# A change to a kernel

A Trainium2 kernel in raw Bass. Each change is traced through the code before it is run; then its result is given, and at the end why.

## The inputs

From the reference program:

~~~python
D_MODEL = 1024
BATCH = 1
SEQ = 128
DEPTH = 2
DEC_BATCH = 1
DEC_SEQ = 512
PAST_LEN = 128
F32 = jnp.float32
EPS = 1e-6
GRID_W = 64
N_EVEN = (DEPTH + 1) // 2
N_ODD = DEPTH // 2
MOD_CHUNKS = 6
H_A = 8
NOPE_DIM = 64
ROPE_DIM = 32
QK_DIM = NOPE_DIM + ROPE_DIM
V_DIM = 64
Q_RANK = 256
KV_RANK = 128
ROPE_BASE = 10000.0
ROPE_PAIRS_PER_AXIS = ROPE_DIM // 4
Q_BLOCK = 128
CONV_CH = D_MODEL // 2
CONV_W = 31
A_IN = Q_RANK + KV_RANK + ROPE_DIM + 2 * CONV_CH
A_OUT = H_A * V_DIM + CONV_CH
H_C = 8
DK = D_MODEL // H_C
DV = D_MODEL // H_C
SHORT_CONV = 3
CHUNK = 64
QKV_DIM = 2 * H_C * DK + H_C * DV
C_IN = QKV_DIM + H_C * DV + 4 * H_C
N_GROUPS = 4
EXPERTS_PER_GROUP = 4
N_EXPERTS = N_GROUPS * EXPERTS_PER_GROUP
TOP_K = 2
D_EXPERT = 256
kernel_name = 'hybrid_mla_conformer_deltanet_hmoe_diffusion_step'
~~~

The reference program's inputs, by name, type and shape:

~~~text
x_prompt: float32 [1, 128, 1024]
x_sample: float32 [1, 512, 1024]
cache_ckv: float32 [1, 1, 128, 128]
cache_krope: float32 [1, 1, 128, 32]
state_fwd: float32 [1, 1, 8, 128, 128]
state_bwd: float32 [1, 1, 8, 128, 128]
c: float32 [1, 1024]
c_ctx: float32 [1024]
w_mod: float32 [2, 1024, 6144]
b_mod: float32 [2, 6144]
g_norm1: float32 [2, 1024]
g_norm2: float32 [2, 1024]
a_w_in: float32 [1, 1024, 1440]
a_g_q_lat: float32 [1, 256]
a_w_uq: float32 [1, 256, 768]
a_g_qn: float32 [1, 96]
a_g_kv_lat: float32 [1, 128]
a_w_uk: float32 [1, 128, 512]
a_w_uv: float32 [1, 128, 512]
a_g_kn: float32 [1, 96]
a_conv_w: float32 [1, 31, 512]
a_conv_b: float32 [1, 512]
a_ln_g: float32 [1, 512]
a_ln_b: float32 [1, 512]
a_w_out: float32 [1, 1024, 1024]
c_w_in: float32 [1, 1024, 4128]
c_conv_w: float32 [1, 3, 3072]
c_a_log: float32 [1, 2, 8]
c_dt_bias: float32 [1, 2, 8]
c_g_onorm: float32 [1, 128]
c_w_out: float32 [1, 1024, 1024]
m_w_gr: float32 [2, 1024, 4]
m_b_gr: float32 [2, 4]
m_w_er: float32 [2, 1024, 16]
m_b_er: float32 [2, 16]
m_w_gate: float32 [2, 16, 1024, 256]
m_w_up: float32 [2, 16, 1024, 256]
m_w_down: float32 [2, 16, 256, 1024]
~~~

## The kernel

This version passes the check below. Parts that the changes do not touch are left out, as marked.

~~~python
from contextlib import ExitStack
from itertools import count
import numpy as np
import concourse.bass as bass
from concourse import mybir
F32 = mybir.dt.float32
I32 = mybir.dt.int32
ALU = mybir.AluOpType
ACT = mybir.ActivationFunctionType
AX = mybir.AxisListType
P = 128
D = 1024
KC = D // P
NT = 5
T = NT * P
SEQ, DEC = 128, 512
EPS = 1e-6
H, NOPE, ROPE, VD = 8, 64, 32, 64
QK = NOPE + ROPE
# ... lines 20 to 23 left out
UPAD = PADC + SEQ + PADC + DEC + PADC
CONV = SEQ + PADC + DEC
# ... lines 26 to 29 left out
CPAD = 1 + SEQ + 1 + DEC + 1
CV = SEQ + 1 + DEC
# ... lines 32 to 34 left out
DE = 256
# ... lines 36 to 41 left out
def const_fields():
# ... lines 43 to 46 left out
    f["tri_f"] = (r <= c)
    f["tri_b"] = (r >= c)
# ... lines 49 to 53 left out
    pos = np.arange(DEC)
# ... lines 55 to 77 left out
CONST_W = [("ident", P), ("tri_f", P), ("tri_b", P), ("ones", P), ("before", P),
# ... lines 79 to 85 left out
def build_program(nc, I, O):
    with ExitStack() as ctx:
# ... lines 88 to 90 left out
        again = {"moe1_gu_w0": ("hd_w0", 192), "moe1_gu_w1": ("hd_w1", 192), "moe1_gu_w2": ("in0_w_u", 48),
# ... lines 92 to 100 left out
                 "hd_cp": ("mod_vec_ev", 3), "hd_silu": ("cond_ready", 1), "hd_rk": ("in_hT_act", 14), "hd_knT": ("mod_raw", 5),
                 "hd_conv": ("mod_col", 2), "hd_kn": ("in_hT_dve", 6),
                 "lg_mm": ("at_s", 40), "lg_ev": ("at_exp", 40), "gt_mm": ("at_tr", 40), "gt_ev": ("at_max", 40),
                 "hd_rows": ("in0_w_lat", 16), "hd_states": ("in0_w_glu", 32)}
        def S(name):
            name = again.get(name, (name, 0))[0]
            if name not in sems:
                sems[name] = ctx.enter_context(nc.semaphore(name))
            return sems[name]
        def count_wait(eng, name, n):
            eng.wait_ge(S(name), n + again.get(name, (name, 0))[1])
# ... lines 112 to 116 left out
        ring = sb("ring", [P, 3, 4096])
        hT = sb("hT", [P, KC, T])
# ... lines 119 to 123 left out
        psum = ctx.enter_context(nc.psum_tensor("psum", [P, 8 * 512], F32))
# ... lines 125 to 136 left out
        def C(name, *dims):
            o, w = CONST_AT[name]
            return view(consts, o, *(dims or (w,)))
# ... lines 140 to 142 left out
        def bank(b, n=512, off=0):
            return psum[:, b * 512 + off:b * 512 + off + n]
# ... lines 145 to 152 left out
        hT_flat = hT[:].rearrange("p k t -> p (k t)")
        ident = C("ident")
# ... lines 155 to 206 left out
        first_slot = [ring[:, 0, :], ring[:, 1, :], ring[:, 2, :], at(12288, 4096)]
        def step_slot(i):
            return at(2048 + 2048 * (i % 2), 2048) if i < MSTEP_IN0 else ring[:, 0, 2048 * (i % 2):2048 * (i % 2 + 1)]
# ... lines 210 to 238 left out
        def block_rows(pe, w, out, k0, k1):
            for k in range(k0, k1):
                for j in range(4):
                    c0 = (k - k0) * 512 + j * P
                    m = pe.matmul(out[32 * j:32 * j + 2, :], cond[:, k, :], w[:, c0:c0 + P], start=(k == 0), stop=(k == KC - 1))
# ... lines 244 to 311 left out
        hT_half = lambda t, half: hT[:, 4 * half:4 * half + 4, tok(t)]
        def modulate_act(act, l, t, half):
            act.wait_ge(S("norm_tr"), l * 4 * NT + 2 * t + half + 1)
            for j in range(4):
                k, c = 4 * half + j, cond_of(t)
                m = act.activation(hT[:, k, tok(t)], bank(2 + (2 * t + half) % 4, P, j * P), ACT.Identity,
                                   scale=mcol[:, l, 1, k, c:c + 1], bias=mcol[:, l, 0, k, c:c + 1])
            m.then_inc(S("in_hT_act"), 1)
        def norm0_act(act):
# ... lines 321 to 323 left out
            act.activation(rstd, ss, ACT.Sqrt, scale=1.0 / D, bias=C("eps")).then_inc(S("norm_rms"), 1)
            act.wait_ge(S("mod_vecT"), 1)
            act.copy(cvecT, bank(0, 48)).then_inc(S("mod_vec_ev"), 1)
            act.wait_ge(S("mod_col_mm"), NCB)
            act.copy(col_rows[0], bank(6)).then_inc(S("mod_vec_ev"), 1)
# ... lines 329 to 336 left out
        def norm0_dve(dve):
# ... lines 338 to 347 left out
            for t in range(NT):
                dve.wait_ge(S("norm_tr"), 2 * t + 2)
                for j in range(4):
                    k, c = 4 + j, cond_of(t)
                    m = dve.tensor_scalar(hT[:, k, tok(t)], bank(2 + (2 * t + 1) % 4, P, j * P),
# ... lines 353 to 384 left out
        qraw = view(ring[:, 1, :], 0, NT, H * QK)
# ... lines 386 to 392 left out
        def in0_sp(sp):
            w_in = I["a_w_in"][0].rearrange("(k p) n -> p k n", p=P)
            def slot(s, k, n):
                return ring[:, s, 0:k * n].rearrange("p (k n) -> p k n", k=k)
# ... lines 397 to 405 left out
            sp.dma_start(ring[:, 0, 0:1536].rearrange("p (k n) -> p k n", k=2),
                         I["a_w_uq"][0].rearrange("(k p) n -> p k n", p=P)).then_inc(S("in0_w_u"), 16)
            sp.dma_start(ring[:, 0, 1536:2048], I["a_w_uk"][0]).then_inc(S("in0_w_u"), 16)
            sp.dma_start(ring[:, 0, 2048:2560], I["a_w_uv"][0]).then_inc(S("in0_w_u"), 16)
# ... lines 410 to 421 left out
        def in0_pe(pe):
            pe.wait_ge(S("in0_w_lat"), 16)
            for t in range(NT):
# ... lines 425 to 428 left out
                for k in range(KC):
                    m = pe.matmul(bank(t % 2, LAT), hT[:, k, tok(t)], ring[:, 0, k * LAT:(k + 1) * LAT],
# ... lines 431 to 433 left out
            for fc in range(CC):
# ... lines 435 to 439 left out
                for o, n, dst in ((SEQ, DEC, (bank(b), bank(b + 1))), (0, SEQ, (bank(b + 2, P), bank(b + 2, P, P)))):
                    for s, out in ((2, dst[0]), (1, dst[1])):
                        for k in range(KC):
                            c0 = k * 512 + fc * P
                            m = pe.matmul(out, ring[:, s, c0:c0 + P], hT[:, k, o:o + n], start=(k == 0), stop=(k == KC - 1))
                        if o == SEQ and s == 2:
# ... lines 446 to 461 left out
            for t in range(NT):
# ... lines 463 to 465 left out
                for half in range(2):
                    for k in range(2):
                        c0 = k * H * QK + half * 384
                        m = pe.matmul(bank(b + half, 384), cqT[:, k, tok(t)], ring[:, 0, c0:c0 + 384],
# ... lines 470 to 472 left out
            for i in range(KVT):
# ... lines 474 to 478 left out
                pe.matmul(bank(b), ckvT[:, tok(i)], ring[:, 0, 1536:2048], start=True, stop=True)
                m = pe.matmul(bank(b + 1), ckvT[:, tok(i)], ring[:, 0, 2048:2560], start=True, stop=True)
# ... lines 481 to 496 left out
        def raw_out(act, steps, dst, src):
            act.wait_ge(S("mod_step_mm"), steps)
            act.copy(dst, src).then_inc(S("mod_raw"), 1)
        def in0_act(act):
            for t in range(NT):
                act.wait_ge(S("in0_lat_mm"), t + 1)
                act.copy(proj[:, t, :], bank(t % 2, LAT)).then_inc(S("in0_lat_ev"), 1)
            act.wait_ge(S("mean_squares"), 1)
            act.activation(lat, lat, ACT.Sqrt).then_inc(S("root_mean_squares"), 1)
            for fc in range(CC):
# ... lines 507 to 510 left out
                act.activation(sg0[:, fc % 2, SEQ:T], bank(b), ACT.Sigmoid)
                act.wait_ge(S("in0_glu_mm"), 2 * fc + 2)
                act.activation(sg0[:, fc % 2, 0:SEQ], bank(b + 2, P), ACT.Sigmoid).then_inc(S("in0_sg"), 1)
# ... lines 514 to 517 left out
            act.copy(ckvT, psum[:, 4 * 512:4 * 512 + KVT * P]).then_inc(S("in0_latT_ev"), 1)
            n = 0
            for t in range(NT):
                b = 2 * (t % 2)
                act.wait_ge(S("in0_q_mm"), t + 1)
                act.copy(qraw[:, t, :].rearrange("p (a b) -> p a b", a=2),
# ... lines 524 to 532 left out
            for i in range(KVT):
                b = 4 + 2 * (i % 2)
                act.wait_ge(S("in0_kv_mm"), i + 1)
                act.copy(kraw[:, i, :].rearrange("p (h d) -> p h d", h=H)[:, :, 0:NOPE],
                         bank(b).rearrange("p (h d) -> p h d", h=H))
                act.copy(vall[:, i, :], bank(b + 1)).then_inc(S("in0_kv_ev"), 1)
# ... lines 539 to 546 left out
            for h in range(H):
                act.wait_ge(S("in0_qkT"), 2 * h + 1)
                g = 2 * h
                act.copy(qT[0:QK, h, :], psum[0:QK, (g % 4) * 1024:(g % 4) * 1024 + T]).then_inc(S("in0_qT"), 1)
# ... lines 551 to 577 left out
        def in0_dve(dve):
# ... lines 579 to 600 left out
            for fc in range(CC):
# ... lines 602 to 604 left out
                s0 = 2 * PADC + SEQ
                dve.tensor_tensor(upad[:, fc, s0:s0 + DEC], bank(b + 1), sg0[:, fc % 2, SEQ:T], ALU.mult)
                dve.tensor_tensor(upad[:, fc, PADC:PADC + SEQ], bank(b + 2, P, P), sg0[:, fc % 2, 0:SEQ], ALU.mult).then_inc(S("in0_u"), 1)
# ... lines 608 to 624 left out
            for raw, rs, gain, n, t0 in ((qraw, ssq, "g_qn", NT, 1), (kraw, ssk, "g_kn", KVT, 2)):
# ... lines 626 to 632 left out
                cs, sn = rep(C("cos", 4, 16), H, 2), rep(C("sin", 4, 16), H, 2)
# ... lines 634 to 675 left out
        def out_product(pe, l, lhs, n, k0, k1):
            nb, t = n // NT, n % NT
            for k in range(k0, k1):
                m = pe.matmul(out_bank(l, n), lhs[:, k, tok(t)], ring[:, OUT_SLOT[l][nb], k * 512:(k + 1) * 512],
                              start=(k == 0), stop=(k == KC - 1))
            return m
        def attn0_pe(pe):
# ... lines 683 to 738 left out
            for t in range(NT):
                o = 0 if t == 0 else SEQ + PADC + (t - 1) * P
# ... lines 741 to 757 left out
        def attn0_act(act):
# ... lines 759 to 769 left out
            for u in range(UNITS):
# ... lines 771 to 776 left out
                act.copy(PTs[u % 2][:, 0:nk * P], psum[:, 4 * 512:4 * 512 + nk * P]).then_inc(S("at_pt"), 1)
                if u == 7:
                    act.wait_ge(S("mod_stored"), 64)
                    act.wait_ge(S("mod_step_mm"), MSTEP_COL)
                    act.copy(col_rows[1], bank(7)).then_inc(S("mod_vec_ev"), 1)
# ... lines 782 to 786 left out
                if u % H == 1 and u > H:
                    qt = u // H - 1
                    act.wait_ge(S("at_oT"), qt + 1)
                    act.copy(catT[:, 0:4, tok(qt)], bank(7).rearrange("p (a b) -> p a b", a=4)).then_inc(S("at_cat"), 1)
            act.wait_ge(S("at_oT"), NT)
            act.copy(catT[:, 0:4, tok(NT - 1)], bank(7).rearrange("p (a b) -> p a b", a=4)).then_inc(S("at_cat"), 1)
# ... lines 793 to 813 left out
                dve.tensor_reduce(mneg[:, u % 2:u % 2 + 1], psum[:, b * 512:b * 512 + nk * P], AX.X, ALU.max, negate=True).then_inc(S("at_max"), 1)
# ... lines 815 to 843 left out
        def narrow_rows(pe, out, w_of, t):
            for k in range(KC):
                j = k % 4
                m = pe.matmul(out[32 * j:32 * j + 32, :], w_of(k), hT[:, k, tok(t)], start=(k < 4), stop=(k >= 4))
            return m
        OUT_SLOT = [(2, 1), (2, 0)]
        def out_pe(pe, l, lhs):
            o = 2 * l + 1
            def project(n):
                nb, t = n // NT, n % NT
                if t == 0:
                    pe.wait_ge(S(f"out{l}_w{nb}"), 16)
                if n >= 4:
                    pe.wait_ge(S("out_ev"), l * (2 * NT) + n - 3)
                early = l == 0 and n < EARLY
                out_product(pe, l, lhs, n, KC // 2 if early else 0, KC).then_inc(S("out_mm"), 1)
# ... lines 860 to 869 left out
            def logit_rows(t):
# ... lines 871 to 875 left out
                narrow_rows(pe, bank(7, P), w, t).then_inc(S("lg_mm"), 1)
            def logits(t):
                count_wait(pe, "lg_ev", l * NT + t + 1)
                return pe.matmul(bank(7, LGC, 256 + t * 32), rows[:, t, :], C("eye32")[:, 0:LGC], start=True, stop=True)
            for n in range(2 * NT):
                project(n)
# ... lines 882 to 894 left out
        def out_act(act, l):
            o = 2 * l + 1
            def features(t):
                for half in range(2):
                    g = 2 * t + half
                    act.wait_ge(S("norm_tr"), o * 2 * NT + g + 1)
                    act.copy(hT[:, 4 * half:4 * half + 4, tok(t)], bank(4 + g % 3).rearrange("p (a b) -> p a b", a=4)).then_inc(S("norm_hT"), 1)
            def logit_copy(t):
                count_wait(act, "lg_mm", l * NT + t + 1)
                act.copy(rows[:, t, :], bank(7, P)).then_inc(S("lg_ev"), 1)
# ... lines 905 to 959 left out
        gu_slot = [ring[:, 0, :], ring[:, 1, :], at(8192, 4096), hT_flat[:, 0:4096]]
        dn_slot = [ring[:, 2, 0:2048], ring[:, 2, 2048:4096], modN_flat[:, 0:2048], modN_flat[:, 2048:4096]]
# ... lines 962 to 1006 left out
        def unread_products(pe, n):
            for _ in range(n):
                pe.matmul(bank(4), ident, consts[:, 0:512], start=True, stop=True)
        def route_pe(pe, l):
            unread_products(pe, 5)
            pe.wait_ge(S("rt_by_dve"), l * 5 + 2)
            pe.matmul(bank(5, (NT + 1) * NE), C("before"), MS.rearrange("p t e -> p (t e)"), start=True, stop=False)
            for d in range(1, NT + 1):
                n = NT + 1 - d
                m = pe.matmul(bank(5, n * NE, d * NE), C("ones"), MS[:, 0:n, :].rearrange("p t e -> p (t e)"), start=False, stop=(d == NT))
            m.then_inc(S("rt_by_pe"), 1)
            unread_products(pe, 8)
# ... lines 1019 to 1024 left out
            unread_products(pe, 12)
# ... lines 1026 to 1028 left out
        def route_dve(dve, l):
# ... lines 1030 to 1033 left out
            def first_max(val, onehot_of):
# ... lines 1035 to 1038 left out
                dve.tensor_tensor(tmp, tmp, rep(C("prefer"), NGR, 1), ALU.mult)
# ... lines 1040 to 1082 left out
            dve.tensor_tensor(te(PX), bank(5, (NT + 1) * NE), C("is_count"), ALU.subtract)
            dve.drain()
            dve.tensor_tensor(ends, rep(te(PX), NT - 1, 2), rep(C("tile_ends"), (NT + 1) * NE, 1), ALU.is_ge)
# ... lines 1086 to 1088 left out
            dve.tensor_tensor_scan(cum, C("ones")[:, 0:NE], Q[:, NT, :], 0.0, ALU.mult, ALU.add)
            dve.tensor_scalar(over, Q[:, 0:NT, :], 1.0, None, ALU.min)
            dve.scalar_tensor_tensor(out=te(V[:, 1]), in0=te(Q[:, 0:NT, :]), scalar=-float(P), in1=te(PX[:, 0:NT, :]), op0=ALU.mult, op1=ALU.add)
            dve.tensor_tensor(V[:, 0], Q[:, 0:NT, :], rep(C("expert"), NT, 1), ALU.add)
# ... lines 1093 to 1095 left out
            dve.scalar_tensor_tensor(out=skip, in0=skip, scalar=float(NE - 1), in1=C("expert"), op0=ALU.add, op1=ALU.subtract)
# ... lines 1097 to 1106 left out
            dve.tensor_tensor(LBx[:, :, 2, :], rep(C("list_no"), 2 * NT, 1), rep(RT[:, 0, :], LT, 2), ALU.is_equal)
            dve.tensor_tensor(onehot[:, 0:NT, :], rep(C("iota"), NT, 1), rep(RT[:, 1, 0:NT], P, 2), ALU.is_equal)
            dve.drain()
            dve.tensor_tensor(LBx[:, :, 0, :], LBx[:, :, 2, :], rep(C("row_id"), LT, 2), ALU.mult)
            dve.tensor_tensor(LBx[:, :, 3, :], LBx[:, :, 2, :], rep(wk.rearrange("p k t -> p (k t)"), LT, 2), ALU.mult)
            for k in range(2):
                m = dve.tensor_tensor(LBx[:, k * NT:(k + 1) * NT, 1, :], LBx[:, k * NT:(k + 1) * NT, 2, :], rep(C("row_id")[:, 0:NT], LT, 2), ALU.mult)
            m.then_inc(S("rt_by_dve"), 1)
            dve.tensor_tensor(onehot[:, NT:2 * NT, :], rep(C("iota"), NT, 1), rep(RT[:, 1, NT:2 * NT], P, 2), ALU.is_equal).then_inc(S("rt_by_dve"), 1)
            dve.tensor_tensor(le, C("extra_no", XTRA, NE), rep(cum, XTRA, 1), ALU.is_ge)
# ... lines 1117 to 1128 left out
            dve.tensor_tensor(idxf, rep(free, 2, 1), C("pad_row", 2, LT), ALU.mult)
# ... lines 1130 to 1133 left out
        GU = 2 * DE
# ... lines 1135 to 1237 left out
        def moe_pe(pe, l):
# ... lines 1239 to 1247 left out
            def gate_up(s, q):
                for half in range(2):
                    for f in range(2):
                        for k in range(KC):
                            c0 = k * GU + half * DE + f * P
                            m = pe.matmul(bank((2, 4)[half] + (1, 3)[half] * q, P, f * P), gu_slot[s][:, c0:c0 + P], xgT[:, q, k, :],
# ... lines 1254 to 1281 left out
        def x_copy(eng, copy, l, t, q, half):
            count_wait(eng, f"moe{l}_xT", t * 2 + 1 + half)
            copy(xgT[:, q, 4 * half:4 * half + 4, :], bank(half).rearrange("p (a b) -> p a b", a=4)).then_inc(S(f"moe{l}_xTc"), 1)
# ... lines 1285 to 1289 left out
        def moe_act(act, l):
# ... lines 1291 to 1293 left out
            x_copy(act, act.copy, l, 0, part(0), 0)
            for t in range(NS):
                gate_silu(t, part(t))
                if t + 1 < NS:
                    x_copy(act, act.copy, l, t + 1, part(t + 1), 0)
                y_copy(act, act.mul, l, t, t % 3, 0, 16 * (t // 3), w_slot[:, t:t + 1])
            n = more_tiles(act)
            with act.Fori(0, n) as i:
                x_copy(act, act.copy, l, i + NS, 1, 0)
                gate_silu(i + NS, 1)
                act.copy(w_act, w_slot[:, bass.ds(i + NS, 1)])
                act.drain()
                y_copy(act, act.mul, l, i + NS, 1, 0, i * 16 + 16 * y1_uses, w_act)
            barrier(act, "act", f"moe{l}")
        def moe_dve(dve, l):
            def hidden(t, q):
                count_wait(dve, f"moe{l}_sg", t + 1)
                count_wait(dve, f"moe{l}_gu_mm", t + 1)
                dve.tensor_tensor(hidT[:, q].rearrange("p a b -> p (a b)"), sgm[:, q, :], bank(4 + 3 * q, DE), ALU.mult).then_inc(S(f"moe{l}_hid"), 1)
            def weigh(out, y, w):
                return dve.tensor_scalar(out, y, w, None, ALU.mult)
            x_copy(dve, dve.tensor_copy, l, 0, part(0), 1)
            for t in range(NS):
                hidden(t, part(t))
                if t + 1 < NS:
                    x_copy(dve, dve.tensor_copy, l, t + 1, part(t + 1), 1)
                y_copy(dve, weigh, l, t, t % 3, 1, 16 * (t // 3), w_slot[:, t:t + 1])
                if t == NS - 4:
                    dve.memset(credit[:, 0:1], 0.0).then_inc(S(f"moe{l}_extra_free"), 1)
            n = more_tiles(dve)
            with dve.Fori(0, n) as i:
                x_copy(dve, dve.tensor_copy, l, i + NS, 1, 1)
                hidden(i + NS, 1)
                dve.tensor_copy(w_dve, w_slot[:, bass.ds(i + NS, 1)])
                dve.drain()
                y_copy(dve, weigh, l, i + NS, 1, 1, i * 16 + 16 * y1_uses, w_dve)
# ... lines 1330 to 1335 stand in the diff
            for t in range(NT):
                sp.dma_start(y1[:, t, :], y2d[t * P:(t + 1) * P, :]).then_inc(S(f"cb_y{t}"), 16)
                sp.dma_start(y2[:, t, :], y2d[T + t * P:T + (t + 1) * P, :]).then_inc(S(f"cb_y{t}"), 16)
        def comb_add(dve, l, t):
            count_wait(dve, f"cb_y{t}", 32 * (l + 1))
            dve.tensor_tensor(y2[:, t, :], y2[:, t, :], y1[:, t, :], ALU.add)
            dve.drain()
            dve.tensor_tensor(y2[:, t, :], y2[:, t, :], modG[:, cond_of(t), :], ALU.mult)
            dve.drain()
            dve.tensor_tensor(X[:, t, :], X[:, t, :], y2[:, t, :], ALU.add).then_inc(S("cb_used"), 1)
        def comb0_act(act):
            def square(t):
                act.wait_ge(S("cb_used"), t + 1)
                act.activation(junk[:], X[:, t, :], ACT.Square, accum_out=ss[:, t:t + 1])
                act.drain()
                act.activation(rstd[:, t:t + 1], ss[:, t:t + 1], ACT.Sqrt, scale=1.0 / D, bias=C("eps")).then_inc(S("norm_rms"), 1)
            for t in range(NT):
                square(t)
                if t >= 1:
                    for half in range(2):
                        modulate_act(act, 1, t - 1, half)
            modulate_act(act, 1, NT - 1, 0)
            barrier(act, "act", "norm1a")
        def comb0_dve(dve):
            def scale(t):
                dve.wait_ge(S("norm_rms"), RMS0[2] + t + 1)
                dve.reciprocal(rstd[:, t:t + 1], rstd[:, t:t + 1])
                dve.drain()
                scale_rows(dve, 2, t)
# ... lines 1365 to 1371 stand in the diff
                    scale(t - 1)
                if t >= 3:
                    gate_copy(t - 3)
            scale(NT - 1)
            gate_copy(NT - 3)
            dve.wait_ge(S("norm_tr"), 4 * NT + 2 * NT)
            for j in range(4):
                k, c, t = 4 + j, 1, NT - 1
                m = dve.tensor_scalar(hT[:, k, tok(t)], bank(2 + (2 * t + 1) % 4, P, j * P),
                                      mcol[:, 1, 1, k, c:c + 1], mcol[:, 1, 0, k, c:c + 1], ALU.mult, ALU.add)
            m.then_inc(S("in_hT_dve"), 1)
            for t in range(NT - 2, NT):
                gate_copy(t)
            barrier(dve, "dve", "norm1a")
# ... lines 1386 to 1391 stand in the diff
            dve.wait_ge(S("side_loads"), 160)
            for t in range(NT):
                comb_add(dve, 1, t)
            barrier(dve, "dve", "comb1")
        G0 = 100
        gts = view(small, G0, NT, 32)
        beta = view(small, G0 + 160, NT, 2, H)
        gg = view(small, G0 + 240, NT, 2, H)
        gab = view(small, G0 + 320, NT, 2, H)
        gc = view(small, G0 + 400, NT, 2, H)
        glast = view(small, G0 + 480, NT, 2, H)
        eg = view(small, G0 + 560, NT, 2, H)
        neg_eg = view(small, G0 + 640, NT, 2, H)
        gcm = view(small, G0, H, 10)
        betam = view(small, G0 + 80, H, 10)
        gcrows = junk[0:H * 10, 0:P]
        dec = view(small, G0 + 720, NT, 2, H)
        elast = view(small, G0 + 800, NT, 2, H)
        ealog = view(small, G0 + 880, 2 * H)
        ZC = QKV
        GC0 = QKV + H * DK
        def heads_sp(sp):
            w_in = I["c_w_in"][0].rearrange("(k p) n -> p k n", p=P)
            sp.wait_ge(S("pe_phase_done"), phase_no["moe0"])
            sp.dma_start(ring[:, 2, 0:KC * 32].rearrange("p (k n) -> p k n", k=KC), w_in[:, :, GC0:GC0 + 32]).then_inc(S("g1_w"), 16)
            comb_sp(sp, 0)
            def head_weights(h):
                s = h % 2
                if h >= 2:
                    count_wait(sp, "hd_pj", 6 * (h - 1))
                dst = ring[:, s, 0:3 * KC * P].rearrange("p (k j n) -> p k j n", k=KC, j=3)
# ... lines 1423 to 1429 left out
            z_slot = lambda s: ring[:, s, :].rearrange("p (k n) -> p k n", k=KC)
# ... lines 1431 to 1436 left out
            for h in range(H):
                if h + 1 < H:
                    decay_rows(h + 1)
                if h >= 1:
                    count_wait(sp, "hd_sv", 10 * h)
                for c, name in ((0, "state_fwd"), (1, "state_bwd")):
                    sp.dma_start(St[:, c, :], I[name][0, 0, h]).then_inc(S(f"hd_st{c}"), 16)
                if h + 2 < H:
                    head_weights(h + 2)
                else:
                    nb = h + 2 - H
                    count_wait(sp, "hd_pj", 6 * (h + 1))
                    sp.dma_start(z_slot(nb), w_in[:, :, ZC + nb * 512:ZC + (nb + 1) * 512]).then_inc(S(f"z1_w{nb}"), 16)
                for c, name in ((2, "new_sf"), (3, "new_sb")):
                    count_wait(sp, "hd_fin", 2 * h + c - 1)
                    sp.dma_start(O[name][0, 0, h], St[:, c, :]).then_inc(S("hd_states"), 16)
            count_wait(sp, "hd_states", 32 * H)
            w_out = I["c_w_out"][0].rearrange("(k p) n -> p k n", p=P)
            for who in WHO:
                sp.wait_ge(S(f"{who}_phase_done"), phase_no["heads1"])
            sp.dma_start(z_slot(2), w_out[:, :, 0:512]).then_inc(S("out1_w0"), 16)
            sp.wait_ge(S("z1_mm"), NT)
            sp.dma_start(z_slot(0), w_out[:, :, 512:1024]).then_inc(S("out1_w1"), 16)
        def gates_pe(pe):
            def gate_rows(t):
                if t == 0:
                    pe.wait_ge(S("g1_w"), 16)
                pe.wait_ge(S("in_hT_act"), NT + (2 * t + 2 if t < NT - 1 else 2 * t + 1))
                if t == NT - 1:
# ... lines 1466 to 1472 stand in the diff
            for t in range(NT):
                norm_tile_pe(pe, 2, t)
                if t >= 3:
                    gate_columns(t - 3)
                if t >= 1:
                    gate_rows(t - 1)
            arrive(pe, "pe")
            gate_columns(NT - 3)
# ... lines 1481 to 1496 stand in the diff
            act.activation(ealog, PRM("a_log"), ACT.Exp)
            act.wait_ge(S("g1_by_act"), 1)
            act.activation(beta.rearrange("p t d h -> p t (d h)"), gts[:, :, 0:16], ACT.Exp, scale=-1.0).then_inc(S("g1_by_act"), 1)
            act.wait_ge(S("g1_by_dve"), 1)
# ... lines 1501 to 1512 stand in the diff
            gr = gts[:, :, 16:32]
            ggf = gg.rearrange("p t d h -> p t (d h)")
            dve.tensor_tensor(ggf, gr, rep(PRM("dt_bias"), NT, 1), ALU.add)
            dve.drain()
            dve.scalar_tensor_tensor(out=gab, in0=gg, scalar=-1.0, in1=gg, op0=ALU.mult, op1=ALU.max).then_inc(S("g1_by_dve"), 1)
            dve.drain()
            dve.tensor_scalar(gg, gg, 0.0, None, ALU.max)
            dve.wait_ge(S("g1_by_act"), 2)
            dve.tensor_scalar(beta, beta, 1.0, None, ALU.add)
            dve.drain()
            dve.reciprocal(beta, beta)
            dve.wait_ge(S("g1_by_act"), 3)
            dve.tensor_tensor(gg, gg, gab, ALU.add)
# ... lines 1526 to 1532 stand in the diff
            for src, dst in ((beta, betam), (gc, gcm)):
                for m0, d, t0, n in ((0, 0, 1, 4), (5, 1, 1, 4), (4, 0, 0, 1), (9, 1, 0, 1)):
                    m = dve.tensor_copy(dst[:, :, m0:m0 + n], src[:, t0:t0 + n, d, :].rearrange("p t h -> p h t"))
            m.then_inc(S("g1_by_dve"), 1)
            dve.wait_ge(S("g1_by_act"), 4)
            dve.tensor_scalar(neg_eg, eg, -1.0, None, ALU.mult)
            dve.tensor_tensor(dec, dec, beta, ALU.mult)
            barrier(dve, "dve", "gates1")
        oacc = at(0, NT, H, DK)
        B1 = 5120
        kn = [at(B1 + 640 * i, NT, DK) for i in range(2)]
        knT = [at(B1 + 1280 + 640 * i, NT, DK) for i in range(2)]
        vt = [at(B1 + 2560 + 640 * i, NT, DK) for i in range(2)]
        AT = [at(B1 + 3840 + 1280 * i, 10, P) for i in range(2)]
        NTm = at(B1 + 6400, 10, P)
        TTc = at(B1 + 7680, 10, 32)
        UUc = at(B1 + 8000, 10, 32)
        PPc = at(B1 + 8320, 10, 32)
        neg = at(B1 + 8640, 10, 32)
        UU = at(B1 + 8960, 10, P)
        TTp = view(ring[:, 2, :], 0, 5, 64)
        PP6 = view(ring[:, 2, :], 320, 5, 64)
        St = view(ring[:, 2, :], 1280, 4, P)
        RR = view(ring[:, 2, :], 1792, 2, P)
        vn = view(ring[:, 2, :], 2048, 2, P)
        vs = view(ring[:, 2, :], 2304, 2, P)
        sqk = view(ring[:, 2, :], 2560, NT, P)
        cp = view(modN_flat, 0, 3, CPAD)
        kf = view(modN_flat, 3 * CPAD, CV)
# ... lines 1562 to 1570 left out
        cols = lambda t: (0 if t == 0 else CV - DEC + (t - 1) * P)
# ... lines 1572 to 1586 left out
        def heads_pe(pe):
            def project(n, c0, c1):
                s = n % 2
                for c in range(c0, c1):
                    u, k = c // KC, c % KC
                    j, half, un = JOB[u // 2], u % 2, 6 * n + u
                    if c == 0:
                        count_wait(pe, f"hd_w{s}", 48 * (n // 2 + 1))
                    if k == 0 and un >= 2:
                        count_wait(pe, "hd_cp", un - 1)
                    o, w = ((0, 3 * P), (3 * P, 2 * P))[half]
                    c0k = (k * 3 + j) * P
                    m = pe.matmul(bank(un % 2, w), ring[:, s, c0k:c0k + P], hT[:, k, o:o + w], start=(k == 0), stop=(k == KC - 1))
                    if k == KC - 1:
                        m.then_inc(S("hd_pj"), 1)
            def project_z(c0, c1):
                for c in range(c0, min(c1, NT * KC)):
                    t, k = c // KC, c % KC
                    if c == 0:
                        pe.wait_ge(S("z1_w0"), 16)
                        count_wait(pe, "hd_cp", 6 * H)
                    if k == 0 and t >= 2:
                        pe.wait_ge(S("z1_ev"), t - 1)
                    m = pe.matmul(bank(t % 2), hT[:, k, tok(t)], ring[:, 0, k * 512:(k + 1) * 512], start=(k == 0), stop=(k == KC - 1))
# ... lines 1611 to 1614 left out
            def k_to_tokens(n):
# ... lines 1616 to 1618 left out
                for t in range(NT):
                    m = pe.transpose(tile_bank(t), kf[:, cols(t):cols(t) + P], ident)
# ... lines 1621 to 1636 left out
            def query_sums(n):
                count_wait(pe, "hd_sq", n + 1)
                for t in range(NT):
                    m = pe.matmul(bank(3, 1, P + t), qsq[:, cols(t):cols(t) + P], C("ones")[:, 0:1], start=True, stop=True)
# ... lines 1641 to 1652 left out
            def levels(h, fill):
# ... lines 1654 to 1702 left out
                for g in range(2):
                    if g == 0:
                        count_wait(pe, "hd_p", 11 * h + 11)
                    else:
                        count_wait(pe, "hd_own", 5 * h + 4)
                    for i in range(5):
                        m = pe.matmul(bank(4 + g, 64, 64 * i)[IN[g], :], PP6[OUT[g], i, :], UU[OUT[g], 5 * g + i, OUT[g]], start=True, stop=True)
                    m.then_inc(S("hd_ut"), 1)
            def keys_on_state(h, si):
                for c, (t, d) in enumerate(STEPS[si]):
                    if si == 1:
                        count_wait(pe, f"hd_st{c}", 16 * (h + 1))
                    else:
                        count_wait(pe, "hd_state", 6 * h + 2 * (si - 2) + c + 1)
                    pe.matmul(bank(xb(c), P), knT[h % 2][:, t, :], St[:, c, :], start=True, stop=True).then_inc(S("hd_ks"), 1)
            def solve(h, si):
                for c, (t, d) in enumerate(STEPS[si]):
                    if si > 0:
                        count_wait(pe, "hd_r", 8 * h + 2 * (si - 1) + c + 1)
                    pe.matmul(solved(c, si), UU[:, MAT[(t, d)], :], RR[:, c, :] if si > 0 else vt[h % 2][:, 0, :],
                              start=True, stop=True).then_inc(S("hd_tr"), 1)
            def queries_on_state(h, si):
                for c, (t, d) in enumerate(STEPS[si]):
                    count_wait(pe, "hd_o", 10 * h + 2 * (si - 1) + c + 1)
                    pe.matmul(bank(yb_(c), P, 2 * P), qf[h % 2][:, cols(t):cols(t) + P], St[:, c, :], start=True, stop=True)
            def values(h, si):
                for c, (t, d) in enumerate(STEPS[si]):
                    count_wait(pe, "hd_vn", 18 * h + 4 * si + ((2 if si < LAST else 1) * (c + 1)))
                    m = pe.matmul(bank(yb_(c), P), AT[h % 2][:, MAT[(t, d)], :], vn[:, c, :], start=True, stop=True)
# ... lines 1732 to 1738 stand in the diff
            project(0, 32, 40)
            key_products(0)
            project(0, 40, 48)
            for h in range(H):
                n = h + 1
                more = n < H
                chunks = count()
                def fill(m):
                    for _ in range(m):
                        c = next(chunks)
                        if more:
                            project(n, c, c + 1)
                        else:
                            project_z(c, c + 1)
                levels(h, fill)
                fill(1)
                count_wait(pe, "hd_u", 7 * (h + 1))
                count_wait(pe, "hd_own", 5 * (h + 1))
                count_wait(pe, "hd_v", h + 1)
                solve(h, 0)
                keys_on_state(h, 1)
                fill(3)
                values(h, 0)
                solve(h, 1)
                fill(3)
                queries_on_state(h, 1)
                values(h, 1)
                fill(1)
# ... lines 1767 to 1796 left out
        def heads_act(act):
            def take_unit(n, u):
                j, half, un = JOB[u // 2], u % 2, 6 * n + u
                count_wait(act, "hd_pj", un + 1)
                if n == 0:
                    count_wait(act, "hd_zero", 2)
                else:
                    count_wait(act, "hd_conv", 3 * (n - 1) + u // 2 + 1)
                b = bank(un % 2)
                if half == 0:
                    act.copy(cp[:, j, 1:1 + SEQ], b[:, 0:P])
                    act.copy(cp[:, j, 2 + SEQ:2 + SEQ + 2 * P], b[:, P:3 * P]).then_inc(S("hd_cp"), 1)
                else:
                    act.copy(cp[:, j, 2 + SEQ + 2 * P:2 + SEQ + DEC], b[:, 0:2 * P]).then_inc(S("hd_cp"), 1)
# ... lines 1811 to 1813 left out
            def silu(n, order, buf):
                count_wait(act, "hd_conv", 3 * n + order + 1)
                act.activation(buf, buf, ACT.Silu).then_inc(S("hd_silu"), 1)
            def distances(n, m0, m1):
# ... lines 1818 to 1821 left out
                for t in range(NT):
                    for d in range(2):
                        m = MAT[(t, d)]
                        if m0 <= m < m1:
                            act.activation(AT[n % 2][:, m, :], gcrow[:, m * P:(m + 1) * P], ACT.Abs, scale=-1.0, bias=gc[:, t, d, n:n + 1])
# ... lines 1827 to 1836 left out
            def key_features(n):
                count_wait(act, "hd_tkn", n + 1)
                act.copy(knT[n % 2][:, 1:NT, :], g3(bank(2), 4))
                act.copy(knT[n % 2][:, 0, :], bank(3, P)).then_inc(S("hd_knT"), 1)
# ... lines 1841 to 1844 left out
                count_wait(act, "hd_at", n + 1)
                act.activation(rq[n % 2], rq[n % 2], ACT.Sqrt, bias=eps_col).then_inc(S("hd_rq"), 1)
            def value_tokens(n):
                count_wait(act, "hd_vT", n + 1)
                act.copy(vt[n % 2][:, 1:NT, :], g3(bank(2), 4))
                act.copy(vt[n % 2][:, 0, :], bank(3, P)).then_inc(S("hd_v"), 1)
            def diagonal_blocks(h):
                count_wait(act, "hd_nt", h + 1)
                for q in range(4):
                    m = act.activation(neg[QD(q), :, :], NTm[QD(q), :, QD(q)], ACT.Copy, scale=-1.0)
                m.then_inc(S("hd_own"), 1)
            def inverse_blocks(h):
                count_wait(act, "hd_t", 10 * h + 10)
                for q in range(4):
                    m = act.copy(TTp[QD(q), :, QD(q % 2)], TTc[QD(q), of(q // 2), :])
                m.then_inc(S("hd_own"), 1)
                for q in range(4):
                    m = act.copy(UU[QD(q), :, QD(q)], UUc[QD(q), :, :])
                m.then_inc(S("hd_own"), 1)
                query_norms(h)
                count_wait(act, "hd_nt_t", 12 * h + 12)
                act.copy(PP6[OUT[1], :, :], g3(bank(7, 320)[OUT[1], :], 5)).then_inc(S("hd_own"), 1)
                value_tokens(h)
                count_wait(act, "hd_ut", 4 * h + 4)
                act.activation(UU[IN[1], of(1), OUT[1]], g3(bank(5, 320)[IN[1], :], 5), ACT.Copy, scale=-1.0).then_inc(S("hd_own"), 1)
            def new_values(h, si):
                for c, (t, d) in enumerate(STEPS[si]):
                    count_wait(act, "hd_tr", 10 * h + 2 * si + c + 1)
# ... lines 1873 to 1883 stand in the diff
            key_features(0)
            take_unit(0, 4)
            diagonal_blocks(0)
            take_unit(0, 5)
            silu(0, 1, qf[0])
            query_squares(0)
            for h in range(H):
                n = h + 1
                more = n < H
                if more:
                    distances(n, 0, 10)
                    decays(n)
                silu(h, 2, vf)
                if more:
                    take_unit(n, 0)
                inverse_blocks(h)
                if more:
                    take_unit(n, 1)
                new_values(h, 0)
                if more:
                    silu(n, 0, kf)
                else:
                    take_z(0)
                    take_z(1)
                new_values(h, 1)
                if more:
                    key_norms(n)
                    take_unit(n, 2)
# ... lines 1912 to 1914 left out
                if more:
                    key_features(n)
                    take_unit(n, 3)
# ... lines 1918 to 1920 left out
                if more:
                    diagonal_blocks(n)
                    take_unit(n, 4)
                new_values(h, 4)
                if more:
                    take_unit(n, 5)
                    silu(n, 1, qf[n % 2])
# ... lines 1928 to 1930 left out
        def heads_dve(dve):
            def conv(n, order, j, buf, taps=range(SC)):
                ch = j * H + n
                w = [PRM("sconv_w")[:, ch * SC + k:ch * SC + k + 1] for k in range(SC)]
                for k in taps:
                    if k == 0:
                        count_wait(dve, "hd_cp", 6 * n + 2 * order + 2)
                        m = dve.tensor_scalar(buf, cp[:, j, 0:CV], w[0], None, ALU.mult)
                    else:
                        dve.drain()
                        m = dve.scalar_tensor_tensor(out=buf, in0=cp[:, j, k:k + CV], scalar=w[k], in1=buf, op0=ALU.mult, op1=ALU.add)
# ... lines 1942 to 2006 left out
            mask_of = lambda lev: C("mask")[:, 32 * lev:32 * lev + 32]
            flat = lambda v, g: v[:, of(g), :].rearrange("p a b -> p (a b)")
            def unit_inverses(h):
# ... lines 2010 to 2012 left out
                dve.tensor_tensor(UUc, UUc, rep(C("eye32"), 10, 1), ALU.add)
# ... lines 2014 to 2016 left out
            dve.memset(eps_col, EPS).then_inc(S("hd_zero"), 1)
            conv(0, 0, 1, kf)
# ... lines 2019 to 2022 left out
            for h in range(H):
# ... lines 2024 to 2047 left out
                for g, b in ((0, 1), (1, 0), (0, 0), (1, 1)):
                    o, n5 = pair(g, b)
                    count_wait(dve, "hd_ut", 4 * h + g + 1)
                    dve.tensor_scalar(UU[QD(n5), of(g), QD(o)], g3(bank(4 + g, 160)[QD(n5), :], 5), -1.0, None, ALU.mult).then_inc(S("hd_u"), 1)
                count_wait(dve, "hd_nt_t", 12 * h + 11)
                dve.tensor_copy(PP6[OUT[0], :, :], g3(bank(6, 320)[OUT[0], :], 5)).then_inc(S("hd_p"), 1)
                query_scales(h)
                count_wait(dve, "hd_ut", 4 * h + 3)
                dve.tensor_scalar(UU[IN[0], of(0), OUT[0]], g3(bank(4, 320)[IN[0], :], 5), -1.0, None, ALU.mult).then_inc(S("hd_u"), 1)
                if more:
                    conv(n, 0, 1, kf)
                residuals(h, 1)
                prompt_states(h)
                outputs(h, 0)
                states(h, 1)
                residuals(h, 2)
                outputs(h, 1)
                if more:
                    normal_keys(n)
                states(h, 2)
                residuals(h, 3)
                outputs(h, 2)
                if more:
                    transition(n)
                states(h, 3)
                residuals(h, 4)
                outputs(h, 3)
                if more:
                    unit_inverses(n)
                    conv(n, 1, 0, qf[n % 2])
# ... lines 2078 to 2087 stand in the diff
                if h >= 1:
                    count_wait(pool, "hd_nt_t", 12 * h)
                pool.tensor_tensor(A[:, 0:5, :], A[:, 0:5, :], rep(C("tri_f"), 5, 1), ALU.mult)
                pool.tensor_tensor(A[:, 5:10, :], A[:, 5:10, :], rep(C("tri_b"), 5, 1), ALU.mult).then_inc(S("hd_masked"), 1)
                count_wait(pool, "hd_masked", 2 * h + 1)
                pool.tensor_tensor(NTm, A, rep(betam[:, h, :], P, 2), ALU.mult).then_inc(S("hd_masked"), 1)
            barrier(pool, "pool", "heads1")
        osq = at(B1 + 8704, NT * H // 2, DK)
        oT = hT
        oss = at(B1 + 11300, NT * H)
        def z1_pe(pe):
            for n in range(NT, 2 * NT):
                nb, t = n // NT, n % NT
                if t == 0:
                    pe.wait_ge(S(f"z1_w{nb}"), 16)
                pe.wait_ge(S("z1_ev"), n - 3)
                for k in range(KC):
                    m = pe.matmul(bank(n % 4), hT[:, k, tok(t)], ring[:, nb, k * 512:(k + 1) * 512], start=(k == 0), stop=(k == KC - 1))
                m.then_inc(S("z1_mm"), 1)
            for g in range(2 * NT):
                t, half = g // 2, g % 2
                b = 4 + g % 4
                pe.wait_ge(S("z1_o"), t + 1)
                if g >= 4:
                    pe.wait_ge(S("z1_oT"), g - 3)
                for j in range(4):
                    k = 4 * half + j
                    m = pe.transpose(bank(b, P, j * P), oacc[:, t, k, :], ident)
                m.then_inc(S("z1_tr"), 1)
            barrier(pe, "pe", "z1")
        def z1_act(act):
# ... lines 2119 to 2123 left out
            for g in range(2 * NT):
# ... lines 2125 to 2127 left out
                act.copy(oT[:, 4 * half:4 * half + 4, tok(t)], bank(b).rearrange("p (a b) -> p a b", a=4)).then_inc(S("z1_oT"), 1)
# ... lines 2129 to 2235 left out
_OUTS = [("y_prompt", (1, SEQ, D)), ("y_sample", (1, DEC, D)), ("new_ckv", (1, 1, SEQ, KVR)), ("new_krope", (1, 1, SEQ, ROPE)),
# ... lines 2237 to 2266 left out
~~~

## The check

Each version is built for the chip and then run in the instruction-level simulator with its race detector on. The run must end, and the outputs must be finite and agree with the reference within bounds. A version can fail by a data race, a semaphore race, a deadlock, NaN or inf, wrong values, a read of memory that it has not written, or a refusal by the build. The simulator fills memory that was never written with NaN and refuses most reads of bytes that still belong to an earlier tile.

## Change 1, to the kernel above

~~~diff
--- before.py
+++ after.py
@@ -1330,6 +1330,7 @@
                 dve.memset(credit[:, 0:1], 0.0).then_inc(S(f"moe{l}_extra_free"), 1)
             barrier(dve, "dve", f"moe{l}")
         grows = at(10240, NT, P)
+        gate_bank = lambda t: bank((7, 1)[t % 2], P)
         def comb_sp(sp, l):
             for who in WHO:
                 sp.wait_ge(S(f"{who}_phase_done"), phase_no[f"moe{l}"])
@@ -1365,7 +1366,7 @@
             dve.wait_ge(S("side_loads"), 96)
             def gate_copy(t):
                 count_wait(dve, "gt_mm", t + 1)
-                dve.tensor_copy(grows[:, t, :], bank(t % 2, P)).then_inc(S("gt_ev"), 1)
+                dve.tensor_copy(grows[:, t, :], gate_bank(t)).then_inc(S("gt_ev"), 1)
             for t in range(NT):
                 comb_add(dve, 0, t)
                 if t >= 1:
@@ -1386,6 +1387,8 @@
         def comb0_pool(pool):
             barrier(pool, "pool", "norm1a")
             load_gate_rows(pool, 1, 2, "mod_bc")
+            pool.memset(cp[:, :, :], 0.0).then_inc(S("hd_zero"), 1)
+            pool.memset(UU, 0.0)
         def comb1_act(act):
             barrier(act, "act", "comb1")
         def comb1_dve(dve):
@@ -1466,7 +1469,7 @@
                     pe.wait_ge(S("in_hT_dve"), NT + 1)
                 if t >= 2:
                     count_wait(pe, "gt_ev", t - 1)
-                narrow_rows(pe, bank(t % 2, P), lambda k: ring[:, 2, k * 32:(k + 1) * 32], t).then_inc(S("gt_mm"), 1)
+                narrow_rows(pe, gate_bank(t), lambda k: ring[:, 2, k * 32:(k + 1) * 32], t).then_inc(S("gt_mm"), 1)
             def gate_columns(t):
                 count_wait(pe, "gt_ev", t + 1)
                 return pe.matmul(bank(6, 32, t * 32), grows[:, t, :], C("eye32"), start=True, stop=True)
@@ -1481,16 +1484,34 @@
             gate_rows(NT - 1)
             gate_columns(NT - 2)
             gate_columns(NT - 1).then_inc(S("g1_by_pe"), 1)
-            unread_products(pe, 6)
+            project_keys(pe, 0, KC)
             pe.wait_ge(S("g1_by_dve"), 2)
             for t in range(NT):
                 for d in range(2):
-                    pe.matmul(bank(1, H, (t * 2 + d) * H), C("tri_b" if d else "tri_f"), gg[:, t, d, :], start=True, stop=True)
+                    pe.matmul(bank(6, H, 256 + (t * 2 + d) * H), C("tri_b" if d else "tri_f"), gg[:, t, d, :], start=True, stop=True)
             m = pe.matmul(bank(2, NT * 2 * H), C("ones"), gg.rearrange("p t d h -> p (t d h)"), start=True, stop=True)
             m.then_inc(S("g1_by_pe"), 1)
+            project_keys(pe, KC, 2 * KC)
             pe.wait_ge(S("g1_by_dve"), 4)
             pe.transpose(psum[0:H * 10, 3 * 512:3 * 512 + P], gcm.rearrange("p h m -> p (h m)"), ident).then_inc(S("g1_by_pe"), 1)
             barrier(pe, "pe", "gates1")
+        def project_keys(pe, c0, c1):
+            for c in range(c0, c1):
+                half, k = c // KC, c % KC
+                if c == 0:
+                    count_wait(pe, "hd_w0", 48)
+                o, w = ((0, 3 * P), (3 * P, 2 * P))[half]
+                m = pe.matmul(bank(half, w), ring[:, 0, (k * 3 + 1) * P:(k * 3 + 2) * P], hT[:, k, o:o + w], start=(k == 0), stop=(k == KC - 1))
+                if k == KC - 1:
+                    m.then_inc(S("hd_pj"), 1)
+        def take_keys(act, half):
+            count_wait(act, "hd_pj", half + 1)
+            if half == 0:
+                count_wait(act, "hd_zero", 1)
+                act.copy(cp[:, 1, 1:1 + SEQ], bank(0, P))
+                act.copy(cp[:, 1, 2 + SEQ:2 + SEQ + 2 * P], bank(0, 2 * P, P)).then_inc(S("hd_cp"), 1)
+            else:
+                act.copy(cp[:, 1, 2 + SEQ + 2 * P:2 + SEQ + DEC], bank(1, 2 * P)).then_inc(S("hd_cp"), 1)
         def gates_act(act):
             act.wait_ge(S("g1_by_pe"), 1)
             act.copy(gts, bank(6, NT * 32).rearrange("p (t c) -> p t c", t=NT)).then_inc(S("g1_by_act"), 1)
@@ -1501,12 +1522,14 @@
             act.activation(gab, gab, ACT.Exp, scale=-1.0)
             act.drain()
             act.activation(gab, gab, ACT.Ln, bias=1.0).then_inc(S("g1_by_act"), 1)
+            take_keys(act, 0)
             act.wait_ge(S("g1_by_dve"), 3)
             act.activation(eg, gc, ACT.Exp)
             act.activation(elast, glast, ACT.Exp)
             act.activation(dec, dec, ACT.Exp).then_inc(S("g1_by_act"), 1)
             act.wait_ge(S("g1_by_pe"), 3)
             act.copy(gcrows, psum[0:H * 10, 3 * 512:3 * 512 + P]).then_inc(S("g1_by_act"), 1)
+            take_keys(act, 1)
             barrier(act, "act", "gates1")
         def gates_dve(dve):
             dve.wait_ge(S("g1_by_act"), 1)
@@ -1526,7 +1549,7 @@
             dve.drain()
             dve.scalar_tensor_tensor(out=ggf, in0=ggf, scalar=-1.0, in1=rep(ealog, NT, 1), op0=ALU.mult, op1=ALU.mult).then_inc(S("g1_by_dve"), 1)
             dve.wait_ge(S("g1_by_pe"), 2)
-            dve.tensor_copy(gc.rearrange("p t d h -> p (t d h)"), bank(1, NT * 2 * H))
+            dve.tensor_copy(gc.rearrange("p t d h -> p (t d h)"), bank(6, NT * 2 * H, 256))
             dve.tensor_copy(glast.rearrange("p t d h -> p (t d h)"), bank(2, NT * 2 * H))
             dve.drain()
             dve.tensor_tensor(dec, glast, gc, ALU.subtract).then_inc(S("g1_by_dve"), 1)
@@ -1732,7 +1755,7 @@
                     if si < LAST:
                         m = pe.matmul(bank(yb_(c), P, P), kn[h % 2][:, t, :], vs[:, c, :], start=True, stop=True)
                     m.then_inc(S("hd_sv"), 1)
-            project(0, 0, 24)
+            project(0, 2 * KC, 24)
             k_to_tokens(0)
             project(0, 24, 32)
             kn_to_features(0)
@@ -1873,11 +1896,9 @@
                     act.mul(vn[:, c, :], solved(c, si), beta[:, t, d, h:h + 1]).then_inc(S("hd_vn"), 1)
                     if si < LAST:
                         act.mul(vs[:, c, :], solved(c, si), dec[:, t, d, h:h + 1]).then_inc(S("hd_vn"), 1)
+            silu(0, 0, kf)
             distances(0, 0, 10)
             decays(0)
-            take_unit(0, 0)
-            take_unit(0, 1)
-            silu(0, 0, kf)
             take_unit(0, 2)
             key_norms(0)
             take_unit(0, 3)
@@ -2078,10 +2099,8 @@
                 outputs(h, 4)
             barrier(dve, "dve", "heads1")
         def heads_pool(pool):
-            pool.memset(UU, 0.0)
             pool.memset(TTp, 0.0)
             pool.drain()
-            pool.memset(cp[:, :, :], 0.0).then_inc(S("hd_zero"), 1)
             for h in range(H):
                 A = AT[h % 2]
                 count_wait(pool, "hd_d", h + 1)
~~~

### Trace

1. Hunks in order.
   - `gate_bank` maps even t to bank 7 and odd t to bank 1. `gate_copy` reads it.
   - `comb0_pool` gains memsets of `cp` (inc `hd_zero`) and `UU`.
   - `narrow_rows` writes `gate_bank(t)`.
   - `gates_pe`: six unread products become `project_keys(pe, 0, KC)`. The cumulative sums move from bank 1 to bank 6, column 256. A second `project_keys` runs before the transpose. `project_keys` and `take_keys` are new (banks 0 and 1, `hd_w0`, `hd_pj`, `hd_zero`, `hd_cp`).
   - `gates_act` gains `take_keys` 0 and 1.
   - `gates_dve` reads `gc` from bank 6.
   - `heads_pe` starts at chunk 16.
   - `heads_act` drops `take_unit(0, 0)` and `take_unit(0, 1)`, and `silu(0, 0, kf)` goes first.
   - `heads_pool` loses two memsets, and its drain now follows only `TTp`.

2. Gate banks. t = 0..4 gives 7, 1, 7, 1, 7. Norm transposes use `2 + (2t+half) % 4`, banks 2 to 5, and gate columns use bank 6, so nothing coincides. For t = 2, PE waits `gt_ev` 1, the copy of t = 0 out of bank 7. For t = 4 it waits 3, the copy of t = 2. For t = 3 it waits 2, freeing bank 1. Writer and reader share one lambda. Moe0's last readers of bank 7 precede the moe0 barriers. Reuse distance is still two.

3. Is bank 0 free when `project_keys(pe, 0, KC)` starts? Gates no longer use it, and x copies of moe0 are behind that phase's end. DVE's `gate_copy(4)` read bank 7, and `gate_columns(4)` waited `gt_ev` 5. Act's copy of `gts` may run at the same time, in bank 6. Disjoint banks throughout, so no collision.

4. Bank 6 reuse. Columns 0..159 hold the gate columns; the sums occupy 256 + 80 = 336, below 512. Could PE write bank 6 while act reads it? PE first waits `g1_by_dve` 2. DVE gets there only after `g1_by_act` 1, which is the `gts` copy itself. Each sum is one matmul with start and stop. By the Trainium skill's PSUM page, start clears the bank's written bits and not data, so neighbouring finished columns survive. DVE reads after `g1_by_pe` 2, which sits on the later bank 2 matmul; the TensorE page says matmuls complete in program order. Offset and width agree: `bank(6, NT*2*H, 256)`.

5. Bank 1 for half 1. The old bank 1 sums have gone. The gate row of t = 3 was copied before `gt_ev` 4, awaited by `gate_columns(3)`. While PE fills bank 1, DVE reads 6 and 2, and act reads 0. The transpose goes to bank 3, whose norm readers finished before `in_hT_act` 14 and `in_hT_dve` 6. The banks hold.

6. Operands of `project_keys`. Half 0: tokens 0..383; half 1: 384..639. Weight column `(k*3+1)*P` equals `(k*3+j)*P` with j = 1; the DVE call `conv(0, 0, 1, kf)` confirms the first job is j = 1. `hT`: `gate_rows(4)` waited `in_hT_act` 5+9 = 14 and `in_hT_dve` 6, so every tile of the modulated features is present. Weights: wait `hd_w0` 48, three loads of 16, as in `project`. PE keeps that wait for its later chunks 16..47, so `project(0, 2 * KC, 24)` needs none.

7. Does `hd_w0` arrive before the gates phase ends? SP waits moe0 and runs `comb_sp`; `head_weights(0)` has no wait for h < 2. Its call stands in the left-out lines 1423 to 1436, so its place relative to `decay_rows(0)` is not shown. `head_weights` is defined directly after `comb_sp`, but that does not fix the order of calls. This stays a residual doubt.

8. Counts of `hd_pj`: two in gates, units 2..5 in heads, six in total for head 0, as `head_weights(2)` expects with `6 * (h - 1)`. `take_keys` waits 1 and 2; `take_unit(0, 2)` waits 3. `hd_cp` has base 3 on `mod_vec_ev`: two copies in norm0 plus one at u = 7 of attention, all earlier. `take_keys` raises it to 2 logical; unit 2 on PE waits 1, unit 3 waits 2, conv waits 2. Any alias of `hd_pj` is in lines left out.

9. Hang test across gates. PE half 0 waits only on weights. DVE needs `g1_by_act` 3, incremented before `take_keys(act, 0)`. Act inside it needs `hd_pj` 1 and pool's `hd_zero`. PE then gets `g1_by_dve` 2, sends `g1_by_pe` 2, DVE sends 3, act proceeds to `g1_by_act` 4, PE's third inc follows `g1_by_dve` 4, act copies `gcrows` and takes half 1 with `hd_pj` 2 already due. No cycle appears.

10. `hd_zero`: is the wait for 1 ambiguous? The other increment is DVE's `eps_col` memset in heads, behind `barrier(dve, "dve", "gates1")`, while act arrives there only after `take_keys`. So only pool's can meet it. `take_unit(0, 2)` still waits 2, before `key_norms(0)`, whose root may use `eps_col`. The removed units' `hd_zero` wait is thus retained.

11. `cp` memset placement. 3 × 643 = 1929 floats at `modN_flat` start; moe0 used that as `dn_slot`. Pool has passed the norm1a barrier, which lies after moe0. `load_gate_rows(pool, 1, 2, ...)` precedes it; its body is left out, while the gate operand of combination is `modG`. Act writes `cp[:, 1, 1:129]`, 130..385 and 386..641, leaving pads 0, 129 and 642 zero, and does so after the memset's own increment.

12. `UU` memset: floats 14080..15359. PE arrived early at norm1a, yet its remaining reads are `hT`, ring and `grows` (10240..10879), disjoint. Norm transposes came before `arrive`. No wait names the memset's completion now. In heads, `pool.drain()` follows it and precedes the `hd_masked` increments. The first writers of `UU` wait `hd_t` 10 (act) or `hd_ut` (DVE), which comes after PE's own wait for `hd_t` 10, whose products use `NTm`, made under `hd_masked`. The same chain covers `TTp`, whose act copies follow `hd_t`. Both memsets are ordered through that drain.

13. Heads act order. `silu(0, 0, kf)` waits `hd_conv` 1; DVE's `conv(0, 0, 1, kf)` waits `hd_cp` 2, already given. It does not need `distances` or `decays` in the lines shown. Act then takes unit 2 from bank 0, PE having waited `hd_cp` 1. `silu` remains the first `hd_silu` increment.

14. Names: `cp`, `UU` and `project_keys` are bound later in `build_program` than the closures using them, which matters only at call time. The memsets are SBUF targets on pool, legal.

15. Weighing: no fault is established. The riskiest new access is act writing `cp` during gates over pool's moved zeros, closed by `count_wait(act, "hd_zero", 1)`; the `UU` zeros are closed by the drain before `hd_masked`. The unseen order of SP calls and hidden aliases leave some doubt. The forecast is a pass.

Verdict before the run: it passes the check (chance of passing: 80 in 100).

### Result

The version passed the check. It also gave the right result on a Trainium2 chip.

## Why change 1 passed

A near version failed with a data race:

~~~text
PsumBankConflict: PSUM bank conflict (core 0): PE WRITE(psum) and the earlier DVE READ(psum) both use PSUM bank 7, partitions 0-31, and nothing orders them: the earlier instruction is DVE instruction #459 and engine PE is only synchronized with DVE instructions through #458.
Prior Instruction I-12546 : DVE TensorCopy wait:S[at_tr]>=41 out=[dt.float32@arena_set+10240:[[16632, 128], [1, 128]]] in=[dt.float32@psum_set+3584:[[4096, 128], [1, 128]]]  update:S[at_max]++1
[cut]
~~~

From that version to this one:

~~~diff
--- before.py
+++ after.py
@@ -1331,5 +1331,5 @@
             barrier(dve, "dve", f"moe{l}")
         grows = at(10240, NT, P)
-        gate_bank = lambda t: bank(7, P, 256 * (t % 2))
+        gate_bank = lambda t: bank((7, 1)[t % 2], P)
         def comb_sp(sp, l):
             for who in WHO:
~~~

The easiest place to break is the bank for the gate rows. `gate_rows(0)` and `gate_rows(1)` write with no wait on `gt_ev`, because that wait stands only under `if t >= 2`. PE may therefore write tile 1 while DVE's `gate_copy(0)` still reads tile 0. The two tiles must lie in different banks, and `gate_bank = lambda t: bank((7, 1)[t % 2], P)` puts them in 7 and 1. From t = 2 on, `count_wait(pe, "gt_ev", t - 1)` covers the tile two back, in the same bank.

The near version used `bank(7, P, 256 * (t % 2))`, with separate columns in one bank. Its message names a DVE read at psum+3584 = 7 × 512, written to +10240, which is `grows` of tile 0. Its wait `at_tr` >= 41 is `gt_mm` 1 on base 40. The PE write is likely that of `gate_rows(1)`: at t = 2 the wait for `gt_ev` 1 would already order this copy.

The rule is in the message and in the Trainium skill's PSUM page: two engines' unordered accesses to one bank and quadrant collide, even at disjoint columns. In the kernel before the change, `bank(t % 2, P)` gave the same protection. Banks 7 and 1 keep it and leave bank 0 free for the first half of `project_keys`.

The trace in hindsight. The forecast was right. Step 2 decided it: banks 7, 1, 7, 1, 7 with waits 1, 2, 3 at t = 2, 3, 4 recount correctly, though it did not spell out that t = 1 has no `gt_ev` wait. Step 12 is false in "its remaining reads are `hT`, ring and `grows`": `gate_columns` also reads `C("eye32")`, and the gates later read `gg` and `gcm`. None of the printed `small` or constant views is `UU`, so its conclusion stands. Step 7 (place of `head_weights(0)`), step 8 (aliases of `hd_pj`), step 11 (body of `load_gate_rows`) and step 12 (the `hd_t` products using `NTm`) rested on left-out lines. The pass shows no fault from these in the simulator; the correct chip run is separate evidence.

To carry over. When a PSUM buffer written by PE and read by DVE is moved, check that tiles whose reuse wait reaches back two trips still alternate between banks, not merely between columns of one bank.
